# A change to a kernel

A Trainium2 kernel in Tile. Each change is traced through the code before it is run; then its result is given, and at the end why.

## The inputs

From the reference program:

~~~python
D_MODEL = 1024
BATCH = 1
SEQ = 256
DEPTH = 2
EPS = 1e-6
MLA_HEADS = 8
MLA_Q_LORA = 256
MLA_KV_LORA = 128
MLA_NOPE = 128
MLA_ROPE = 64
MLA_V = 128
MLA_QK = MLA_NOPE + MLA_ROPE
MLA_IN = MLA_Q_LORA + MLA_KV_LORA + MLA_ROPE
ROPE_THETA = 10000.0
Q_BLOCK = 128
MLSTM_HEADS = 8
MLSTM_V = D_MODEL // MLSTM_HEADS
MLSTM_QK = MLSTM_V // 2
MLSTM_QK_TOT = MLSTM_HEADS * MLSTM_QK
MLSTM_V_TOT = MLSTM_HEADS * MLSTM_V
MLSTM_IN = 2 * MLSTM_QK_TOT + MLSTM_V_TOT + D_MODEL + 2 * MLSTM_HEADS
MLSTM_CHUNK = 64
CONV_W = 4
GATE_CAP = 15.0
D_FF = 7 * D_MODEL // 2
N_EXPERTS = 8
TOP_K = 2
N_EVEN = (DEPTH + 1) // 2
N_ODD = DEPTH // 2
kernel_name = 'hybrid_mla_mlstm_moe_trunk'
~~~

The reference program's inputs, by name, type and shape:

~~~text
x: float32 [1, 256, 1024]
positions: int32 [1, 256]
norm_mix: float32 [2, 1024]
norm_ffn: float32 [2, 1024]
final_norm: float32 [1024]
mla_w_in: float32 [1, 1024, 448]
mla_q_norm: float32 [1, 256]
mla_w_qb: float32 [1, 256, 1536]
mla_kv_norm: float32 [1, 128]
mla_w_kvb: float32 [1, 128, 2048]
mla_w_out: float32 [1, 1024, 1024]
mlstm_w_in: float32 [1, 1024, 3088]
mlstm_conv_w: float32 [1, 4, 1024]
mlstm_conv_b: float32 [1, 1024]
mlstm_gate_b: float32 [1, 16]
mlstm_head_norm: float32 [1, 1024]
mlstm_w_out: float32 [1, 1024, 1024]
ffn_w_gate: float32 [1, 1024, 3584]
ffn_w_up: float32 [1, 1024, 3584]
ffn_w_down: float32 [1, 3584, 1024]
moe_router: float32 [1, 1024, 8]
moe_w_gate: float32 [1, 8, 1024, 3584]
moe_w_up: float32 [1, 8, 1024, 3584]
moe_w_down: float32 [1, 8, 3584, 1024]
~~~

## The kernel

This version passes the check below. Parts that the changes do not touch are left out, as marked.

~~~python
from contextlib import ExitStack
from functools import partial
import numpy as np
import concourse.bass as bass
import concourse.tile as tile
from concourse import mybir
from concourse.masks import make_identity
from concourse._compat import with_exitstack
F32 = mybir.dt.float32
F32R = mybir.dt.float32r
BF16 = mybir.dt.bfloat16
I32 = mybir.dt.int32
AF = mybir.ActivationFunctionType
OP = mybir.AluOpType
AX = mybir.AxisListType
P = 128
S = 256
NT = S // P
D = 1024
KB = D // P
EPS = 1e-6
HEADS = 8
Q_LORA, KV_LORA, NOPE, ROPE, VD = 256, 128, 128, 64, 128
QK = NOPE + ROPE
MLA_IN = Q_LORA + KV_LORA + ROPE
DFF = 3584
NCH = DFF // 512
NE = 8
MASKED = -1e30
SHIFT = 1000.0
TWO_PI = 6.283185307179586
NB_RAW = 9
NB_HI = 4
NB_LO = 4
AHEAD = 3
WARM1 = 0
PER = 1
POOL = 0
WARM2 = 2
FIRST = 2
SECOND = 3
T_LAG = 2
START0 = 5
START1 = 1
START2 = 6
START3 = 2
START4 = 4
EARLY = (4, 0, 0), (4, 0, 1), (0, 0, 0), (0, 0, 1)
def _parts_of_two_pi():
    parts, rest = [], TWO_PI
    for bits in (8, 8, 8):
        m, e = np.frexp(rest)
        piece = float(np.ldexp(np.floor(m * 2**bits), e - bits))
        parts.append(piece)
        rest -= piece
    parts.append(float(np.float32(rest)))
    return parts
@with_exitstack
def trunk(ctx: ExitStack, tc: tile.TileContext, out, rope_inv, x, positions, norm_mix, norm_ffn,
# ... lines 60 to 63 left out
    one = ctx.enter_context(tc.tile_pool(name="one", bufs=1))
    weights = ctx.enter_context(tc.tile_pool(name="weights", bufs=1))
    big = ctx.enter_context(tc.tile_pool(name="big", bufs=1))
    work = ctx.enter_context(tc.tile_pool(name="work", bufs=2))
    psum = ctx.enter_context(tc.tile_pool(name="psum", bufs=1, space=bass.MemoryType.PSUM))
    count = [0]
    def uniq(name):
        count[0] += 1
        return f"{name}_{count[0]}"
    def const(shape, dtype, name):
        return one.tile(shape, dtype, name=name, tag=name)
    def bigt(shape, dtype, name):
        return big.tile(shape, dtype, name=uniq(name), tag="big", bufs=6)
    SHARED = {"lat": "hid", "qr": "act", "rope_u": "ye_hi", "rope_v": "ye_lo", "pr": "act", "pT": "hid",
              "conv": "hid", "qks": "act", "y": "hid",
              "pack0": "hT_hi", "pack1": "hT_lo", "pack2": "ye_hi", "pos_i": "oh", "pos_f": "oh", "ang": "ohT", "turns": "ohT",
              "rows": "hT_hi", "rb": "oh", "g_rows": "oh", "nM": "ye_hi", "gr": "ohT", "Mr": "ohT"}
    def tmp(shape, dtype, name):
        tag = SHARED.get(name, name)
        return work.tile(shape, dtype, name=uniq(name), tag=tag, bufs={"act": 3, "junk": 1}.get(tag, 2))
    def ps(tag, shape, dtype=F32):
        return psum.tile(shape, dtype, name=uniq("ps_" + tag), tag=tag, bufs=4)
    def load(src, shape, key=None):
        if key in early:
            return early.pop(key)
        n = int(np.prod(shape[1:]))
        t = weights.tile([P, 2048], F32, name=uniq("raw"), tag="raw", bufs=NB_RAW)
        v = t[:, :n]
        if len(shape) == 3:
            v = v.rearrange("p (k c) -> p k c", k=shape[1])
        nc.sync.dma_start(v, src)
        return v
    early = {}
    held = []
    chores = []
    def load_early(src, key):
        early[key] = bigt([P] + list(src.shape[1:]), F32, "early")
        nc.gpsimd.dma_start(early[key], src)
    class Stream:
        def __init__(self):
            self.items, self.ready, self.later, self.at = [], [], [], 0
        def piece(self, src, shape, use, after=None, key=None):
            raw = []
            def get(j):
                if not raw:
                    raw.append(load(src, shape, key))
                v = raw[0]
                return split(v[:, 2 * j:2 * j + 2] if shape[1] == 4 else v[:, j])
            self.items.append((lambda: get(0), lambda w: use(0, w), None))
            self.items.append((lambda: get(1), lambda w: use(1, w), after))
        def fill(self, upto):
            while len(self.ready) < upto and self.at + len(self.ready) < len(self.items):
                self.ready.append(self.items[self.at + len(self.ready)][0]())
        def soon(self, n, f):
            self.later.append([n, f])
# ... lines 119 to 131 left out
    def split(v, sub=nc.vector):
        shape = list(v.shape)
        n = int(np.prod(shape[1:]))
        hi = weights.tile([P, 1024], F32R, name=uniq("whi"), tag="whi", bufs=NB_HI)[:, :n]
        lo = weights.tile([P, 1024], F32R, name=uniq("wlo"), tag="wlo", bufs=NB_LO)[:, :n]
        if len(shape) == 3:
            hi = hi.rearrange("p (k c) -> p k c", k=shape[1])
            lo = lo.rearrange("p (k c) -> p k c", k=shape[1])
        for _ in range(PER):
            if chores:
                chores.pop(0)()
        with ExitStack() as order:
            if held:
                for ins in held.pop(0):
                    order.enter_context(tc.issue_after(ins))
            nc.scalar.copy(hi, v)
            if sub:
                sub.tensor_sub(lo, v, hi.bitcast(F32))
        return hi, lo
    def mm3(o, l, r, start, stop):
        nc.tensor.matmul(o, l[0], r[0], start=start, stop=False)
        nc.tensor.matmul(o, l[0], r[1], start=False, stop=False)
        nc.tensor.matmul(o, l[1], r[0], start=False, stop=stop)
    def cols(w):
        return w.rearrange("(k p) c -> p k c", p=P)
    ident = const([P, P], F32, "ident")
    make_identity(nc, ident)
    xs = const([P, NT, D], F32, "xs")
# ... lines 160 to 162 left out
    PACKS = [("pack0", [(norm_mix[0:1].rearrange("l (b p) -> (l b) p", p=P), 8)]),
# ... lines 164 to 169 left out
    NCOL = 83
    COL_MIX0, COL_Q, COL_KV, COL_FFN, COL_MIX1, COL_CW, COL_CB, COL_HN = 0, 8, 10, 11, 27, 35, 67, 75
    packs = []
    def load_pack(i, queue):
        name, parts = PACKS[i]
        n = sum(rows for _, rows in parts)
        pack = tmp([n, P], F32, name)
        at_row = 0
        for src, rows in parts:
            queue.dma_start(pack[at_row:at_row + rows], src)
            at_row += rows
        packs.append((pack, n))
    load_pack(0, nc.scalar)
    pos_i = tmp([NT, P], I32, "pos_i")
    nc.gpsimd.dma_start(pos_i, positions.rearrange("o (b p) -> (o b) p", p=P))
    inv = const([P, ROPE // 2], F32, "inv")
    nc.scalar.dma_start(inv, rope_inv.to_broadcast([P, ROPE // 2]))
    raw_in = [load(cols(mla_w_in[0])[:, 4 * i:4 * i + 4], [P, 4, MLA_IN]) for i in range(2)]
    load_pack(1, nc.sync)
    raw_qb = [load(cols(mla_w_qb[0])[:, k], [P, HEADS * QK]) for k in range(2)]
    raw_kvb = load(mla_w_kvb[0], [P, HEADS * (NOPE + VD)])
    load_pack(2, nc.sync)
    gate_b = const([P, 2 * HEADS], F32, "gate_b")
    nc.gpsimd.dma_start(gate_b, mlstm_gate_b.to_broadcast([P, 2 * HEADS]))
    raw_g = const([P, KB, 2 * HEADS], F32, "raw_g")
    nc.sync.dma_start(raw_g, cols(mlstm_w_in[0])[:, :, 3072:3088])
    filler = const([P, 512], BF16, "filler")
    nc.vector.memset(filler, 1.0)
    def keep_warm(n):
        p = ps("b", [P, 512])
        for _ in range(n):
            nc.tensor.matmul(p, filler[:, :P], filler, start=True, stop=True)
    keep_warm(START0)
    identb = const([P, P], BF16, "identb")
    nc.gpsimd.tensor_copy(identb, ident)
    maskq = const([P, 3, P], BF16, "maskq")
    masks = const([P, 3, P], BF16, "masks")
    for m, sign in ((maskq, 1), (masks, -1)):
        nc.gpsimd.memset(m, 0.0)
        for b in (0, 2):
            nc.gpsimd.affine_select(out=m[:, b], in_=m[:, b], compare_op=OP.is_ge, fill=MASKED, base=0,
                                    pattern=[[-sign, P]], channel_multiplier=sign)
    upto = const([P, P], F32, "upto")
    nc.gpsimd.memset(upto, 1.0)
    nc.gpsimd.affine_select(out=upto, in_=upto, compare_op=OP.is_ge, fill=0.0, base=0,
                            pattern=[[1, P]], channel_multiplier=-1)
    ones = const([P, P], F32, "ones")
    nc.gpsimd.memset(ones, 1.0)
    beforeb = const([P, P], BF16, "beforeb")
    nc.gpsimd.memset(beforeb, 1.0)
    nc.gpsimd.affine_select(out=beforeb, in_=beforeb, compare_op=OP.is_gt, fill=0.0, base=0,
                            pattern=[[1, P]], channel_multiplier=-1)
    onesb = const([P, P], BF16, "onesb")
    nc.gpsimd.memset(onesb, 1.0)
    slots = const([P, S], F32, "slots")
    nc.gpsimd.iota(slots, pattern=[[1, S]], base=-int(SHIFT), channel_multiplier=0,
                   allow_small_or_imprecise_dtypes=True)
    earlier = const([P, NE, NE], F32, "earlier")
    nc.gpsimd.memset(earlier, 1.0)
    nc.gpsimd.affine_select(out=earlier, in_=earlier, compare_op=OP.is_gt, fill=0.0, base=0,
                            pattern=[[1, NE], [-1, NE]], channel_multiplier=0)
    R = 32 + HEADS
    gg = const([P, NT, R], F32, "gg")
# ... lines 233 to 238 left out
    def to_columns(i, c0):
        pack, n = packs[i]
        p = ps("b", [P, n])
        nc.tensor.transpose(p, pack, ident[:n, :n])
        nc.vector.tensor_copy(col[:, c0:c0 + n], p)
    def gain(i):
        return col[:, i:i + 1]
# ... lines 246 to 269 left out
    def rsqrt(ssq, scales, name):
        y, steps = rsqrt_steps(ssq, scales, name)
        for step in steps:
            step()
        return y
    def square_sum(src, acc):
        junk = tmp([P, 1024], BF16, "junk")[:, :int(np.prod(src.shape[1:]))]
        nc.scalar.activation(junk, src, AF.Square, accum_out=acc)
    class Turned:
        def __init__(self, gain0):
            self.gain0, self.p = gain0, {}
        def turn(self, b, h):
            for k in range(4 * h, 4 * h + 4):
                if b == 0 and k % 2 == 0:
                    self.p[k // 2] = ps("a", [P, 2, S])
                nc.tensor.transpose(self.p[k // 2][:, k % 2, b * P:(b + 1) * P], xs[:, b, k * P:(k + 1) * P], ident)
        def parts(self, h):
            if h == 0:
                self.pair = bigt([P, KB, S], F32R, "xT_hi"), bigt([P, KB, S], F32R, "xT_lo")
            for k in (4 * h, 4 * h + 2, 4 * h + 1, 4 * h + 3):
                last = gain_split(self.pair[0][:, k:k + 1], self.pair[1][:, k:k + 1], self.p[k // 2][:, k % 2:k % 2 + 1],
                           self.gain0 + k)
            held[:] = [[(), last], [(), held[-1] if held else (), last, last]][h]
        def done(self, b, h):
            if h == 1:
                for bb in range(NT):
                    self.turn(bb, b)
                self.parts(b)
            if (b, h) == (1, 1):
                self.ssq = tmp([P, NT], F32, "turned_s")
                for bb in range(NT):
                    square_sum(xs[:, bb], self.ssq[:, bb:bb + 1])
        def rsqrt(self, name):
            return rsqrt(self.ssq, [(0, NT, D)], name)
    def gain_split(hi, lo, t, i):
        n = t.shape[1]
        for j in range(n):
            first = nc.scalar.activation(hi[:, j], t[:, j], AF.Copy, scale=gain(i + j))
            second = nc.vector.scalar_tensor_tensor(lo[:, j], t[:, j], gain(i + j), hi[:, j].bitcast(F32),
                                                    op0=OP.mult, op1=OP.subtract)
        return first.ins, second.ins
    def tok(pair, k, b):
        return pair[0][:, k, b * P:(b + 1) * P], pair[1][:, k, b * P:(b + 1) * P]
    def at(pair, *idx):
        return pair[0][idx], pair[1][idx]
    def add_to_x(p, b, h):
        nc.vector.tensor_add(xs[:, b, h * 512:(h + 1) * 512], p, xs[:, b, h * 512:(h + 1) * 512])
    def in_order():
        return tc.manual_schedule(engines={nc.tensor.engine, nc.vector.engine, nc.scalar.engine})
    class Out:
        def __init__(self, w, done=None):
            self.w, self.done = w, done
            self.acc = {(b, h): ps("b", [P, 512]) for b in range(NT) for h in range(2)}
        def rows(self, i, pair, then=None):
            raw = load(cols(self.w)[:, 2 * i:2 * i + 2], [P, 2, D])
            wps = [split(raw[:, kk]) for kk in range(2)]
            if then:
                then()
            final = i == KB // 2 - 1
            order = [(kk, h, b) for kk in range(2) for h in range(2) for b in range(NT)]
            if final:
                order.sort(key=lambda o: o[1:])
            for kk, h, b in order:
                mm3(self.acc[b, h], tok(pair, kk, b), at(wps[kk], slice(None), slice(h * 512, h * 512 + 512)),
                    i + kk == 0, final and kk == 1)
                if final and kk == 1:
                    add_to_x(self.acc[b, h], b, h)
                    if self.done:
                        self.done(b, h)
    def rope_steps(dst, src, cb, sb, n, on=nc.vector):
        H = ROPE // 2
        cb = cb[:, None, :].to_broadcast([P, n, H])
        sb = sb[:, None, :].to_broadcast([P, n, H])
        steps = []
        for half, cu, cv, op in ((slice(0, H), cb, sb, on.tensor_sub), (slice(H, ROPE), sb, cb, on.tensor_add)):
            u = tmp([P, HEADS, H], F32, "rope_u")[:, :n]
            v = tmp([P, HEADS, H], F32, "rope_v")[:, :n]
            steps += [partial(on.tensor_mul, u, src[:, :, :H], cu),
                      partial(on.tensor_mul, v, src[:, :, H:], cv),
                      partial(op, dst[:, :, half], u, v)]
        return steps
    def rope(*args):
        for f in rope_steps(*args):
            f()
# ... lines 354 to 356 left out
    pos_f = tmp([NT, P], F32, "pos_f")
# ... lines 358 to 370 left out
    ang = tmp([P, NT, ROPE // 2], F32, "ang")
    turns = tmp([P, NT, ROPE // 2], F32, "turns")
# ... lines 373 to 378 left out
    for part in _parts_of_two_pi():
# ... lines 380 to 382 left out
    rx, more = rsqrt_steps(ssq, [(0, NT, D)], "mix0")
    steps += more
    def step(n=1):
        for _ in range(min(n, len(steps))):
            steps.pop(0)()
    aT = bigt([P, KB, S], F32R, "xT_hi"), bigt([P, KB, S], F32R, "xT_lo")
    def x_block(k):
        gain_split(aT[0][:, k:k + 1], aT[1][:, k:k + 1], x_p[k // 2][:, k % 2:k % 2 + 1], COL_MIX0 + k)
        step(2)
# ... lines 392 to 394 left out
    def in_split(i, sub=nc.vector):
        w = split(raw_in[i // 2][:, 2 * (i % 2):2 * (i % 2) + 2], sub)
        step(2)
        return w
    def in_products(i, w, b):
        for l, r in ((0, 0), (1, 0), (0, 1)):
            for kk in range(2):
                k = 2 * i + kk
                nc.tensor.matmul(proj[b][:, :MLA_IN], aT[l][:, k, b * P:(b + 1) * P], w[r][:, kk],
                                 start=k + l + r == 0, stop=k == KB - 1 and r == 1)
    def q_split(k, half, sub=nc.vector):
        return split(raw_qb[k][:, half * 4 * QK:(half + 1) * 4 * QK], sub)
    QSUB = nc.gpsimd, nc.gpsimd
# ... lines 408 to 420 left out
    nc.scalar.activation(cos, turns, AF.Sin, scale=-1.0, bias=half_pi)
# ... lines 422 to 430 left out
    def lat_squares(b):
        square_sum(proj[b][:, :Q_LORA], ssq[:, b:b + 1])
        square_sum(proj[b][:, Q_LORA:Q_LORA + KV_LORA], ssq[:, NT + b:NT + b + 1])
# ... lines 434 to 454 left out
    scale = QK ** -0.5
    cq = const([P, NT, 2, ROPE // 2], F32, "cq")
# ... lines 457 to 462 left out
    def lat_block(k):
        gain_split(cT_hi[:, k:k + 1], cT_lo[:, k:k + 1], lat_p[k % 2][:, k // 2:k // 2 + 1], COL_Q + k)
# ... lines 465 to 471 left out
    def q_rotary(wq4, b):
        p = ps("a", [P, 4, ROPE])
        for k in range(2):
            mm3(p, tok(cT, k, b), at(wq4[k], slice(None), slice(None), slice(NOPE, QK)), k == 0, k == 1)
        return p
    def by_head(wq):
        return [tuple(w.rearrange("p (h c) -> p h c", h=4) for w in wk) for wk in wq]
    qr_first = [q_rotary(by_head(wq_first), b) for b in range(NT)]
    rows = tmp([P, 2, S], F32, "rows")
# ... lines 481 to 494 left out
    def rotary_key():
        kr_p = ps("b", [P, S])
        for b in range(NT):
            kr = tmp([P, 2, ROPE], F32, "kr")
            cx = tmp([P, 2, ROPE // 2], F32, "cx")
            for i, table in enumerate((cos, sin)):
                nc.vector.tensor_scalar(cx[:, i], table[:, b], rx[:, b:b + 1], None, op0=OP.mult)
            rope(kr, lats[b][:, 384:].rearrange("p (n c) -> p n c", n=2), cx[:, 0], cx[:, 1], 2)
            nc.tensor.transpose(kr_p[:, b * P:(b + 1) * P], kr, ident)
        nc.scalar.copy(krT[:ROPE, 0], kr_p[:ROPE])
        nc.scalar.copy(krT[ROPE:, 1], kr_p[ROPE:])
    vt = bigt([P, NT, D], F32, "vt")
    probs, outs = [], []
    def attend(h, pr, q, k):
# ... lines 509 to 523 left out
        for b in range(NT):
            blk = slice(b, 2 * b + 1)
            nc.vector.tensor_scalar(pr[:, blk], pr[:, blk], sm[:, b:b + 1], None, op0=OP.mult)
    def heads_out(h2):
        o = ps("a", [P, 2, S])
        for j in range(2):
# ... lines 530 to 537 left out
        hi = tmp([P, 2, S], F32R, "hT_hi")
        lo = tmp([P, 2, S], F32R, "hT_lo")
# ... lines 540 to 586 left out
    out_mla = Out(mla_w_out[0], x_ffn.done)
    for h2 in range(HEADS // 2):
        if h2 >= 2:
            outs.append(heads_out(h2))
        if h2:
            out_mla.rows(h2 - 1, outs[h2 - 1])
    with in_order():
        out_mla.rows(HEADS // 2 - 1, outs[-1])
    def ffn_gains():
        gains = []
        for h in range(2):
            gains.append(tmp([P, 512], F32, ("ye_hi", "ye_lo")[h]))
            nc.gpsimd.dma_start(gains[h], norm_ffn[1:2, h * 512:(h + 1) * 512].to_broadcast([P, 512]))
        return gains
    def router_pair(g):
        t = bigt([P, 2, D], F32, "wr")
        nc.gpsimd.dma_start(t, router_rows[None, 2 * g:2 * g + 2].to_broadcast([P, 2, D]))
        return t
    def times_ffn_gain(t, gains):
        for h in range(2):
            part = slice(h * 512, (h + 1) * 512)
            nc.gpsimd.tensor_mul(t[:, :, part], t[:, :, part], gains[h][:, None, :].to_broadcast([P, 2, 512]))
    def dot(acc, a, b):
        junk = tmp([P, 1024], BF16, "junk")
        nc.vector.tensor_tensor_reduce(junk, a, b, 1.0, 0.0, OP.mult, OP.add, acc)
    wr = [router_pair(g) for g in range(NE // 2)]
    gains = ffn_gains()
    for t in wr:
        times_ffn_gain(t, gains)
    wo_wr = const([P, KB, NE], F32, "wo_wr")
    x_wr = const([P, NT, NE], F32, "x_wr")
    w_out_piece = {}
    def out_dot(k, e):
        if k % 2 == 0 and e == 0:
            w_out_piece[0] = load(cols(mlstm_w_out[0])[:, k:k + 2], [P, 2, D])
        dot(wo_wr[:, k, e:e + 1], w_out_piece[0][:, k % 2], wr[e // 2][:, e % 2])
    chores += [partial(out_dot, k, e) for k in range(KB) for e in range(NE)]
    class Chunk:
        def __init__(self, aT, r, nb, wg, wu, wd, c, down, before):
            self.nb, self.wd, self.c, self.down = nb, wd, c, down
            self.hid = []
            act = []
            for which, w in enumerate((wg, wu)):
                p = [ps("a", [P, 512]) for _ in range(nb)]
                for i in range(2):
                    raw = load(cols(w)[:, 4 * i:4 * i + 4, c * 512:(c + 1) * 512], [P, 4, 512])
                    for k2 in range(2):
                        wp = split(raw[:, 2 * k2:2 * k2 + 2])
                        for b in range(nb):
                            for kk in range(2):
                                k = 4 * i + 2 * k2 + kk
                                mm3(p[b], tok(aT, k, b), at(wp, slice(None), kk), k == 0, k == KB - 1)
                for b in range(nb):
                    if which == 0:
                        a = tmp([P, 512], F32, "act")
                        nc.scalar.activation(a, p[b], AF.Silu, scale=r[:, b:b + 1])
                        act.append(a)
                    else:
                        hid = tmp([P, 512], F32, "hid")
                        nc.vector.scalar_tensor_tensor(hid, p[b], r[:, b:b + 1], act[b], op0=OP.mult, op1=OP.mult)
                        self.hid.append(hid)
                if which == 0 and before:
                    before.transposed()
        def transposed(self, tags=("hT_hi", "hT_lo")):
            self.parts = parts = []
            for b in range(self.nb):
                t = ps("a", [P, 4, P])
                for j in range(4):
                    nc.tensor.transpose(t[:, j], self.hid[b][:, j * P:(j + 1) * P], ident)
                hi = tmp([P, 4, P], F32R, tags[0])
                lo = tmp([P, 4, P], F32R, tags[1])
                nc.scalar.copy(hi, t)
                nc.vector.tensor_sub(lo, t, hi.bitcast(F32))
                parts.append((hi, lo))
        def finish(self, i):
            k = 4 * self.c + 2 * i
            raw = load(cols(self.wd)[:, k:k + 2], [P, 2, D])
            self.down(self.c, i, self.parts, [split(raw[:, kk]) for kk in range(2)])
# ... lines 665 to 667 left out
    x_mix = Turned(COL_MIX1)
    def dense_down(c, i, parts, wps):
        final = c == NCH - 1 and i == 1
        order = [(kk, h, b) for kk in range(2) for h in range(2) for b in range(NT)]
        if final:
            order.sort(key=lambda o: o[1:])
        for kk, h, b in order:
# ... lines 675 to 682 left out
    last = None
    for c in range(NCH):
        ch = Chunk(aT, r, NT, ffn_w_gate[0], ffn_w_up[0], ffn_w_down[0], c, dense_down, last)
        if last:
# ... lines 687 to 689 left out
            last.finish(1)
        last = ch
    last.finish(0)
    with in_order():
        last.finish(1)
    while chores:
        chores.pop(0)()
    aT = x_mix.pair
    w1 = mlstm_w_in[0]
    wg = weights.tile([P, KB, 2, 2 * HEADS], F32R, name=uniq("whi"), tag="whi", bufs=NB_HI)
    nc.scalar.copy(wg[:, :, 0], raw_g)
    nc.vector.tensor_sub(wg[:, :, 1], raw_g, wg[:, :, 0].bitcast(F32))
    qk = bigt([P, KB, S], F32, "qk")
    def by_channel(piece):
        p2 = [ps("a", [P, 2, S]) for _ in range(2)]
        for i in range(2):
            raw = load(cols(w1)[:, 4 * i:4 * i + 4, piece * 512:(piece + 1) * 512], [P, 4, 512])
            for k2 in range(2):
                wp = split(raw[:, 2 * k2:2 * k2 + 2])
                for j in range(4):
                    for kk in range(2):
                        k = 4 * i + 2 * k2 + kk
                        mm3(p2[j // 2][:, j % 2], at(wp, slice(None), kk, slice(j * P, (j + 1) * P)),
                            at(aT, slice(None), k), k == 0 and j % 2 == 0, k == KB - 1 and j % 2 == 1)
        return p2
    def convolved(c, p):
        src = tmp([P, S], F32, "qks")
        nc.vector.tensor_mul(src, p, rb)
        cv = tmp([P, S], F32, "conv")
        nc.scalar.activation(cv, src, AF.Identity, scale=gain(COL_CW + 3 * 8 + c), bias=gain(COL_CB + c))
        on = nc.vector
        for d in range(1, 4):
            on.scalar_tensor_tensor(cv[:, d:], src[:, :S - d], gain(COL_CW + (3 - d) * 8 + c), cv[:, d:],
                                    op0=OP.mult, op1=OP.add)
        nc.scalar.activation(qk[:, c], cv, AF.Silu)
    def x_dot(b, e):
        dot(x_wr[:, b, e:e + 1], xs[:, b], wr[e // 2][:, e % 2])
    gains = ffn_gains()
    def again(g):
        wr[g] = router_pair(g)
        times_ffn_gain(wr[g], gains)
    chores += [partial(x_dot, b, e) for e in range(4) for b in range(NT)]
    chores[4:4] = [partial(again, 2)]
    chores += [partial(again, 3)]
    chores += [partial(x_dot, b, e) for e in range(4, 8) for b in range(NT)]
    pq = by_channel(0)
    rx = x_mix.rsqrt("mix1")
    rb_p = ps("b", [P, S])
    for b in range(NT):
        nc.tensor.matmul(rb_p[:, b * P:(b + 1) * P], rx[:, b:b + 1].to_broadcast([P, P]), ident, start=True, stop=True)
    rb = tmp([P, S], F32, "rb")
    nc.scalar.copy(rb, rb_p)
    G = 2 * HEADS
    rows_p = ps("b", [2 * G, S])
# ... lines 744 to 747 left out
    g_rows = tmp([2 * G, S], F32, "g_rows")
# ... lines 749 to 757 left out
    nc.scalar.activation(gl, gl, AF.Tanh, scale=1.0 / 15.0)
# ... lines 759 to 773 left out
    gr = tmp([R, S], F32, "gr")
    nc.vector.tensor_copy(gr, gp)
    Mr = tmp([R, S], F32, "Mr")
    nc.vector.tensor_tensor_scan(Mr, gr, gr, 0.0, op0=OP.max, op1=OP.max)
    nM = tmp([R, 3, P], F32R, "nM")
# ... lines 779 to 791 left out
    pq = by_channel(1)
    def by_token(c0):
        pv = [ps("a", [P, 512]) for _ in range(NT)]
        for i in range(2):
            raw = load(cols(w1)[:, 4 * i:4 * i + 4, c0:c0 + 512], [P, 4, 512])
            for k2 in range(2):
                wp = split(raw[:, 2 * k2:2 * k2 + 2])
                for b in range(NT):
                    for kk in range(2):
                        k = 4 * i + 2 * k2 + kk
                        mm3(pv[b], tok(aT, k, b), at(wp, slice(None), kk), k == 0, k == KB - 1)
        return pv
    while chores:
        chores.pop(0)()
    wo_pair = const([P, KB, 2, NE], F32R, "wo_pair")
    nc.scalar.copy(wo_pair[:, :, 0], wo_wr)
    nc.vector.tensor_sub(wo_pair[:, :, 1], wo_wr, wo_pair[:, :, 0].bitcast(F32))
    vx = bigt([P, NT, HEADS, VD + 1], F32, "vx")
    nc.gpsimd.memset(vx[:, :, :, VD:], 1.0)
    for piece in range(2):
        pv = by_token(1024 + piece * 512)
        if piece == 0:
            for c in range(4):
                convolved(4 + c, pq[c // 2][:, c % 2])
        else:
            nc.scalar.activation(floor, floor, AF.Exp)
        for b in range(NT):
            nc.scalar.activation(vx[:, b, 4 * piece:4 * piece + 4, :VD], pv[b].rearrange("p (h c) -> p h c", h=4),
                                 AF.Copy, scale=rx[:, b:b + 1])
    wts = [bigt([P, 4, 3, P], F32, "wts") for _ in range(2)]
    for h in range(HEADS):
        e = ps("b", [P, 3, P])
        ef = e.rearrange("p a c -> p (a c)")
        nc.tensor.matmul(ef, identb, masks.rearrange("p a c -> p (a c)"), start=True, stop=False)
        nc.tensor.matmul(ef, pick[:, h:h + 1].to_broadcast([R, P]), nM.rearrange("p a c -> p (a c)"),
                         start=False, stop=True)
        ex = tmp([P, 3, P], F32, "pr")
        nc.scalar.activation(ex[:, 0:2], e[:, 0:2], AF.Exp, bias=gg[:, 0, h:h + 1])
        nc.scalar.activation(ex[:, 2], e[:, 2], AF.Exp, bias=gg[:, 1, h:h + 1])
        s = ps("b", [P, 3, P])
        part = slice((h % 2) * 64, (h % 2) * 64 + 64)
# ... lines 833 to 839 left out
    for h in range(HEADS):
# ... lines 841 to 850 left out
        hm.append(wt[:, 0:2])
        nc.vector.tensor_copy(hm[h], n[:, :, :VD])
    nc.vector.reciprocal(den, den)
    nc.vector.tensor_mul(hsq, hsq, den)
    nc.vector.tensor_mul(hsq, hsq, den)
    r = rsqrt(hsq, [(0, NT * HEADS, VD)], "head")
    nc.vector.tensor_mul(r, r, den)
    og = bigt([P, NT, D], F32, "og")
    for piece in range(2):
        pv = by_token(2048 + piece * 512)
        for b in range(NT):
            nc.scalar.activation(og[:, b, piece * 512:(piece + 1) * 512], pv[b], AF.Sigmoid, scale=rx[:, b:b + 1])
    for e, c, i in EARLY[:3]:
        load_early(cols(moe_w_down[0, e])[:, 4 * c + 2 * i:4 * c + 2 * i + 2], (e, c, i))
    x_gain = bigt([P, NT, D], F32, "x_gain")
    ssq_h = const([P, 2, NT], F32, "ssq_h")
    lg = const([P, NT, NE], F32, "lg")
    gt = const([P, NT, NE, NE], F32, "gt")
    eq = const([P, NT, NE, NE], F32, "eq")
    rank = const([P, NT, NE], F32, "rank")
    sel = const([P, NT, NE], BF16, "sel")
    slot = const([P, NT, NE], F32, "slot")
    gains = ffn_gains()
    def times_gain(b, h):
        part = slice(h * 512, (h + 1) * 512)
        nc.vector.tensor_mul(x_gain[:, b, part], xs[:, b, part], gains[h])
    def square(b, h):
        square_sum(xs[:, b, h * 512:(h + 1) * 512], ssq_h[:, h, b:b + 1])
    def compare():
        full = [P, NE, NE]
        for b in range(NT):
            other = lg[:, b][:, None, :].to_broadcast(full)
            mine = lg[:, b][:, :, None].to_broadcast(full)
            nc.vector.tensor_tensor(gt[:, b], other, mine, op=OP.is_gt)
            nc.vector.tensor_tensor(eq[:, b], other, mine, op=OP.is_equal)
            nc.vector.tensor_mul(eq[:, b], eq[:, b], earlier)
        nc.vector.tensor_add(gt, gt, eq)
        nc.vector.tensor_reduce(rank, gt, axis=AX.X, op=OP.add)
        nc.vector.tensor_scalar(sel, rank, 2.0, None, op0=OP.is_lt)
    l_rows = ps("a", [2 * NE, S])
    def logit_rows(i, pair):
        for j in range(2):
            k = 2 * i + j
            for n in range(2):
                nc.tensor.matmul(l_rows, wo_pair[:, k].rearrange("p a e -> p (a e)"), pair[n][:, j],
                                 start=k + n == 0, stop=k == KB - 1 and n == 1)
    def logit_copy():
        l_sb.append(tmp([2 * NE, S], F32, "g_rows"))
        nc.scalar.copy(l_sb[0], l_rows)
    l_sb, l_p, pp = [], [], []
    def logits():
        l_p.append(ps("a", [P, NT, 2, NE]))
        for b in range(NT):
            nc.tensor.transpose(l_p[0][:, b].rearrange("p a c -> p (a c)"), l_sb[0][:, b * P:(b + 1) * P],
                                ident[:2 * NE, :2 * NE])
        nc.vector.tensor_add(lg, x_wr, l_p[0][:, :, 0])
        nc.vector.tensor_add(lg, lg, l_p[0][:, :, 1])
        compare()
    def places():
        pp.append(ps("a", [P, 3, NE]))
        p = pp[0]
        nc.tensor.matmul(p[:, 0], beforeb, sel[:, 0], start=True, stop=True)
        nc.tensor.matmul(p[:, 1], onesb, sel[:, 0], start=True, stop=False)
        nc.tensor.matmul(p[:, 1], beforeb, sel[:, 1], start=False, stop=True)
        nc.tensor.matmul(p[:, 2], onesb, sel[:, 0], start=True, stop=False)
        nc.tensor.matmul(p[:, 2], onesb, sel[:, 1], start=False, stop=True)
        nc.vector.scalar_tensor_tensor(slot, sel, -SHIFT, p[:, 0:2], op0=OP.mult, op1=OP.add)
        ohs.append(one_hot(0, 0))
    ohs = []
    def one_hot(e, base):
        oh = tmp([P, NT, P], F32, "oh")
        for b in range(NT):
            nc.vector.tensor_scalar(oh[:, b], slots[:, base:base + P], slot[:, b, e:e + 1], None, op0=OP.is_equal)
        return oh
    def to_experts(b, h):
        times_gain(b, h)
        square(b, h)
        (logits, places, None, None)[2 * h + b] and (logits, places, None, None)[2 * h + b]()
    out_mlstm = Out(mlstm_w_out[0], to_experts)
    before = None
    for h2 in range(HEADS // 2):
        t = ps("a", [P, 2, S])
        y = tmp([P, 2, NT, VD], F32, "y")
        for j in range(2):
            h = 2 * h2 + j
            for b in range(NT):
                nc.vector.scalar_tensor_tensor(y[:, j, b], hm[h][:, b], r[:, 2 * h + b:2 * h + b + 1],
                                               og[:, b, h * VD:(h + 1) * VD], op0=OP.mult, op1=OP.mult)
                nc.tensor.transpose(t[:, j, b * P:(b + 1) * P], y[:, j, b], ident)
        hi = tmp([P, 2, S], F32R, "hT_hi")
        lo = tmp([P, 2, S], F32R, "hT_lo")
        gain_split(hi, lo, t, COL_HN + 2 * h2)
        if before:
            out_mlstm.rows(h2 - 1, before)
        before = hi, lo
        logit_rows(h2, before)
    tokens, act, hid, hT, acc, frow = {}, {}, {}, {}, {}, []
    def expert_chunk(e, c):
        chunk = slice(c * 512, (c + 1) * 512)
        for w, after in ((moe_w_gate, gated), (moe_w_up, upped)):
            p = []
            for i in range(2):
                moe.piece(cols(w[0, e])[:, 4 * i:4 * i + 4, chunk], [P, 4, 512], partial(inner, e, i, p),
                          partial(after, e, c, p) if i else None)
    def inner(e, i, p, j, w):
        if i + j == 0:
            p.append(ps("a", [P, 512]))
        xg = tokens[e][0]
        for kk in range(2):
            k = 4 * i + 2 * j + kk
            mm3(p[0], (xg[:, 0, k], xg[:, 1, k]), at(w, slice(None), kk), k == 0, k == KB - 1)
    def gated(e, c, p):
        act[e, c] = tmp([P, 512], F32, "act")
        nc.scalar.activation(act[e, c], p[0], AF.Silu, scale=tokens[e][2])
        if c == 3 and e + 1 < NE:
            oh = one_hot(e + 1, 0)
            pair = bigt([P, 2, KB, P], F32R, "xg")
            for k4 in range(2):
                moe.soon(2 + 2 * k4, partial(gather, oh, pair, k4))
            moe.soon(6, lambda: tokens.update({e + 1: (pair, by_slot(oh, F32R), scales(oh))}))
        elif c == 3:
            frow.append(bigt([P, D], F32, "frow"))
            nc.gpsimd.dma_start(frow[0], final_norm[None, :].to_broadcast([P, D]))
# ... lines 974 to 976 left out
        def transposed():
            t = ps("a", [P, 4, P])
            for j in range(4):
                nc.tensor.transpose(t[:, j], h[:, j * P:(j + 1) * P], ident)
            hi = tmp([P, 4, P], F32R, "hT_hi")
            lo = tmp([P, 4, P], F32R, "hT_lo")
            nc.scalar.copy(hi, t)
            nc.vector.tensor_sub(lo, t, hi.bitcast(F32))
            hT[e, c] = hi, lo
        moe.soon(T_LAG, transposed)
    def expert_down(e, c):
        for i in range(2):
            moe.piece(cols(moe_w_down[0, e])[:, 4 * c + 2 * i:4 * c + 2 * i + 2], [P, 2, D], partial(outer, e, c, i),
                      partial(summed, e) if i and c == NCH - 1 else None, (e, c, i))
    def outer(e, c, i, j, w):
        k = 2 * i + j
        for h in range(2):
            if c + k == 0:
                acc[h] = ps("b", [P, 512])
            mm3(acc[h], at(hT[e, c], slice(None), k), at(w, slice(None), slice(h * 512, h * 512 + 512)),
                c + k == 0, c == NCH - 1 and k == 3)
# ... lines 998 to 1013 left out
    def scatter(e, h, b, ye):
        ohT = tokens[e][1]
        p = ps("b", [P, 512])
        for n, part in enumerate(ye):
            nc.tensor.matmul(p, ohT[:, b * P:(b + 1) * P], part, start=n == 0, stop=n == 1)
        xo = xs[:, b, h * 512:(h + 1) * 512]
        nc.vector.scalar_tensor_tensor(xo, p, cw[:, b, e:e + 1], xo, op0=OP.mult, op1=OP.add)
    moe = Stream()
    for e in range(NE):
        for c in range(NCH):
            expert_chunk(e, c)
            if e + c:
                expert_down(*((e, c - 1) if c else (e - 1, NCH - 1)))
    expert_down(NE - 1, NCH - 1)
    for e, c, i in EARLY[3:]:
        load_early(cols(moe_w_down[0, e])[:, 4 * c + 2 * i:4 * c + 2 * i + 2], (e, c, i))
    region = ExitStack()
    region.enter_context(in_order())
    logit_copy()
    out_mlstm.rows(HEADS // 2 - 1, before, partial(moe.fill, FIRST))
    is1 = const([P, NT, NE], F32, "is1")
    is2 = const([P, NT, NE], F32, "is2")
    top = const([P, 2, NT], F32, "top")
    tt = const([P, NT, NE], F32, "tt")
    cw = const([P, NT, NE], F32, "cw")
    most = const([P, 1], F32, "most")
    over = const([1, 1], I32, "over")
    def two_best():
        nc.vector.tensor_scalar(is2, rank, 1.0, None, op0=OP.is_equal)
        nc.vector.tensor_reduce(top[:, 0], lg, axis=AX.X, op=OP.max)
        nc.vector.tensor_mul(tt, lg, is2)
        nc.vector.tensor_reduce(most, pp[0][:, 2], axis=AX.X, op=OP.max)
        nc.vector.tensor_reduce(top[:, 1], tt, axis=AX.X, op=OP.add)
    def their_weights():
        nc.vector.tensor_sub(top[:, 1], top[:, 1], top[:, 0])
        nc.vector.tensor_scalar(is1, rank, 0.0, None, op0=OP.is_equal)
        nc.vector.tensor_scalar(over, most[0:1], float(P), None, op0=OP.is_gt)
        nc.vector.tensor_mul(top[:, 1], top[:, 1], r)
        nc.scalar.activation(top[:, 0], top[:, 1], AF.Sigmoid, scale=-1.0)
        nc.scalar.activation(top[:, 1], top[:, 1], AF.Sigmoid)
    def combine_weights():
        for b in range(NT):
            nc.vector.tensor_scalar(cw[:, b], is1[:, b], top[:, 0, b:b + 1], None, op0=OP.mult)
        for b in range(NT):
            nc.vector.scalar_tensor_tensor(cw[:, b], is2[:, b], top[:, 1, b:b + 1], cw[:, b], op0=OP.mult, op1=OP.add)
    def by_slot(oh, dtype):
        ohT = tmp([P, S], dtype, "ohT")
        t = ps("a", [P, S])
        for b in range(NT):
            nc.tensor.transpose(t[:, b * P:(b + 1) * P], oh[:, b], ident)
        nc.scalar.copy(ohT, t)
        return ohT
    def scales(oh):
        p = ps("a", [P, 1])
        for b in range(NT):
            nc.tensor.matmul(p, oh[:, b], r[:, b:b + 1], start=b == 0, stop=b == NT - 1)
        scale = tmp([P, 1], F32, "scale")
        nc.vector.tensor_copy(scale, p)
        return scale
    def gathered(oh, k4):
        t = ps("a", [P, 4, P])
        for b in range(NT):
            for j in range(4):
                k = 4 * k4 + j
                nc.tensor.matmul(t[:, j], x_gain[:, b, k * P:(k + 1) * P], oh[:, b],
                                 start=b + j == 0, stop=b == NT - 1 and j == 3)
        return t
    def gather(oh, pair, k4):
        t = gathered(oh, k4)
        hi, lo = pair[:, 0, 4 * k4:4 * k4 + 4], pair[:, 1, 4 * k4:4 * k4 + 4]
        nc.scalar.copy(hi, t)
        nc.vector.tensor_sub(lo, t, hi.bitcast(F32))
    oh = ohs[0]
# ... lines 1087 to 1090 left out
    pair = bigt([P, 2, KB, P], F32R, "xg")
# ... lines 1092 to 1146 left out
        for h, part in enumerate(halves):
# ... lines 1148 to 1154 left out
        for part in halves:
            nc.sync.dma_start(ov[:, b, part], xg[:, b, part])
_INS = ["x", "positions", "norm_mix", "norm_ffn", "final_norm", "mla_w_in", "mla_q_norm", "mla_w_qb",
# ... lines 1158 to 1160 left out
def kernel(**inputs):
# ... lines 1162 to 1167 left out
    args = {"rope_inv": nc.dram_tensor("rope_inv_dram", inv.shape, F32, kind="ExternalInput").ap()}
    for name in _INS:
        a = np.ascontiguousarray(inputs[name])
        arrays[f"{name}_dram"] = a
        args[name] = nc.dram_tensor(f"{name}_dram", a.shape, mybir.dt.from_np(a.dtype), kind="ExternalInput").ap()
    rows = np.ascontiguousarray(np.swapaxes(inputs["moe_router"][0], 0, 1))
    arrays["router_rows_dram"] = rows
    args["router_rows"] = nc.dram_tensor("router_rows_dram", rows.shape, F32, kind="ExternalInput").ap()
    args["out"] = nc.dram_tensor("out_dram", (1, S, D), F32, kind="ExternalOutput").ap()
# ... lines 1177 to 1181 left out
~~~

## The check

Each version is built for the chip and then run in the instruction-level simulator with its race detector on. The run must end, and the outputs must be finite and agree with the reference within bounds. A version can fail by a data race, a semaphore race, a deadlock, NaN or inf, wrong values, a read of memory that it has not written, or a refusal by the build. The simulator fills memory that was never written with NaN and refuses most reads of bytes that still belong to an earlier tile. Tile gives a tile its slot at its first write; tiles of one tag take their slots in the order in which the code first writes them, while other ready work may be reordered; a deadlock over slots is found when the kernel is built.

## Change 1, to the kernel above

~~~diff
--- before.py
+++ after.py
@@ -29,12 +29,15 @@
 MASKED = -1e30
 SHIFT = 1000.0
 TWO_PI = 6.283185307179586
-NB_RAW = 9
+NB_RAW = 10
 NB_HI = 4
 NB_LO = 4
 AHEAD = 3
 WARM1 = 0
 PER = 1
+AT0 = 4
+AT1 = 6
+AT2 = 4
 POOL = 0
 WARM2 = 2
 FIRST = 2
@@ -45,7 +48,7 @@
 START2 = 6
 START3 = 2
 START4 = 4
-EARLY = (4, 0, 0), (4, 0, 1), (0, 0, 0), (0, 0, 1)
+EARLY = (4, 0, 0), (4, 0, 1), (0, 1, 1), (6, 0, 0)
 def _parts_of_two_pi():
     parts, rest = [], TWO_PI
     for bits in (8, 8, 8):
@@ -76,11 +79,11 @@
         return big.tile(shape, dtype, name=uniq(name), tag="big", bufs=6)
     SHARED = {"lat": "hid", "qr": "act", "rope_u": "ye_hi", "rope_v": "ye_lo", "pr": "act", "pT": "hid",
               "conv": "hid", "qks": "act", "y": "hid",
-              "pack0": "hT_hi", "pack1": "hT_lo", "pack2": "ye_hi", "pos_i": "oh", "pos_f": "oh", "ang": "ohT", "turns": "ohT",
-              "rows": "hT_hi", "rb": "oh", "g_rows": "oh", "nM": "ye_hi", "gr": "ohT", "Mr": "ohT"}
+              "pack0": "hT_hi", "pack1": "hT_lo", "pack2": "ye_hi", "pos_i": "oh", "pos_f": "slots", "ang": "ohT", "turns": "ohT",
+              "gt": "oh", "eq": "ohT", "raw_g": "ohT", "rg": "ohT", "kr": "ohT", "cx": "oh", "rows": "hT_hi", "rb": "slots", "g_rows": "oh", "nM": "ye_hi", "gr": "ohT", "Mr": "ohT"}
     def tmp(shape, dtype, name):
         tag = SHARED.get(name, name)
-        return work.tile(shape, dtype, name=uniq(name), tag=tag, bufs={"act": 3, "junk": 1}.get(tag, 2))
+        return work.tile(shape, dtype, name=uniq(name), tag=tag, bufs={"junk": 1, "oh": 1, "slots": 1}.get(tag, 2))
     def ps(tag, shape, dtype=F32):
         return psum.tile(shape, dtype, name=uniq("ps_" + tag), tag=tag, bufs=4)
     def load(src, shape, key=None):
@@ -191,14 +194,12 @@
     load_pack(2, nc.sync)
     gate_b = const([P, 2 * HEADS], F32, "gate_b")
     nc.gpsimd.dma_start(gate_b, mlstm_gate_b.to_broadcast([P, 2 * HEADS]))
-    raw_g = const([P, KB, 2 * HEADS], F32, "raw_g")
-    nc.sync.dma_start(raw_g, cols(mlstm_w_in[0])[:, :, 3072:3088])
-    filler = const([P, 512], BF16, "filler")
-    nc.vector.memset(filler, 1.0)
+    onesb = const([P, P], BF16, "onesb")
+    nc.vector.memset(onesb, 1.0)
     def keep_warm(n):
         p = ps("b", [P, 512])
         for _ in range(n):
-            nc.tensor.matmul(p, filler[:, :P], filler, start=True, stop=True)
+            nc.tensor.matmul(p, onesb, onesb[:, None, :].to_broadcast([P, 4, P]), start=True, stop=True)
     keep_warm(START0)
     identb = const([P, P], BF16, "identb")
     nc.gpsimd.tensor_copy(identb, ident)
@@ -219,11 +220,6 @@
     nc.gpsimd.memset(beforeb, 1.0)
     nc.gpsimd.affine_select(out=beforeb, in_=beforeb, compare_op=OP.is_gt, fill=0.0, base=0,
                             pattern=[[1, P]], channel_multiplier=-1)
-    onesb = const([P, P], BF16, "onesb")
-    nc.gpsimd.memset(onesb, 1.0)
-    slots = const([P, S], F32, "slots")
-    nc.gpsimd.iota(slots, pattern=[[1, S]], base=-int(SHIFT), channel_multiplier=0,
-                   allow_small_or_imprecise_dtypes=True)
     earlier = const([P, NE, NE], F32, "earlier")
     nc.gpsimd.memset(earlier, 1.0)
     nc.gpsimd.affine_select(out=earlier, in_=earlier, compare_op=OP.is_gt, fill=0.0, base=0,
@@ -320,16 +316,18 @@
         def __init__(self, w, done=None):
             self.w, self.done = w, done
             self.acc = {(b, h): ps("b", [P, 512]) for b in range(NT) for h in range(2)}
-        def rows(self, i, pair, then=None):
+        def weights(self, i):
             raw = load(cols(self.w)[:, 2 * i:2 * i + 2], [P, 2, D])
-            wps = [split(raw[:, kk]) for kk in range(2)]
-            if then:
-                then()
+            return [split(raw[:, kk]) for kk in range(2)]
+        def rows(self, i, pair, wps=None, between={}):
+            wps = wps or self.weights(i)
             final = i == KB // 2 - 1
             order = [(kk, h, b) for kk in range(2) for h in range(2) for b in range(NT)]
             if final:
                 order.sort(key=lambda o: o[1:])
-            for kk, h, b in order:
+            for n, (kk, h, b) in enumerate(order):
+                if n in between:
+                    between[n]()
                 mm3(self.acc[b, h], tok(pair, kk, b), at(wps[kk], slice(None), slice(h * 512, h * 512 + 512)),
                     i + kk == 0, final and kk == 1)
                 if final and kk == 1:
@@ -592,34 +590,34 @@
             out_mla.rows(h2 - 1, outs[h2 - 1])
     with in_order():
         out_mla.rows(HEADS // 2 - 1, outs[-1])
-    def ffn_gains():
-        gains = []
-        for h in range(2):
-            gains.append(tmp([P, 512], F32, ("ye_hi", "ye_lo")[h]))
-            nc.gpsimd.dma_start(gains[h], norm_ffn[1:2, h * 512:(h + 1) * 512].to_broadcast([P, 512]))
-        return gains
+    rows_at = ctx.enter_context(tc.tile_pool(name="rows_at", bufs=1, space=bass.MemoryType.DRAM))
+    gain_router = rows_at.tile([NE, D], F32, name="gain_router")
+    rg = tmp([NE * KB, 2, P], F32, "rg")
+    nc.gpsimd.dma_start(rg[:, 0], router_rows.rearrange("e (k q) -> (e k) q", q=P))
+    for e in range(NE):
+        nc.gpsimd.dma_start(rg[e * KB:(e + 1) * KB, 1], norm_ffn[1].rearrange("(k q) -> k q", q=P))
+    nc.gpsimd.tensor_mul(rg[:, 0], rg[:, 0], rg[:, 1])
+    nc.gpsimd.dma_start(gain_router.rearrange("e (k q) -> (e k) q", q=P), rg[:, 0])
     def router_pair(g):
-        t = bigt([P, 2, D], F32, "wr")
-        nc.gpsimd.dma_start(t, router_rows[None, 2 * g:2 * g + 2].to_broadcast([P, 2, D]))
-        return t
-    def times_ffn_gain(t, gains):
-        for h in range(2):
-            part = slice(h * 512, (h + 1) * 512)
-            nc.gpsimd.tensor_mul(t[:, :, part], t[:, :, part], gains[h][:, None, :].to_broadcast([P, 2, 512]))
+        return gain_router[None, 2 * g:2 * g + 2].to_broadcast([P, 2, D])
     def dot(acc, a, b):
         junk = tmp([P, 1024], BF16, "junk")
         nc.vector.tensor_tensor_reduce(junk, a, b, 1.0, 0.0, OP.mult, OP.add, acc)
-    wr = [router_pair(g) for g in range(NE // 2)]
-    gains = ffn_gains()
-    for t in wr:
-        times_ffn_gain(t, gains)
-    wo_wr = const([P, KB, NE], F32, "wo_wr")
+    wr = []
+    for g in range(NE // 2):
+        wr.append(bigt([P, 2, D], F32, "wr"))
+        nc.gpsimd.dma_start(wr[g], router_pair(g))
+    wo_wr = one.tile([P, KB, NE], F32, name="wo_wr", tag="maskq")
     x_wr = const([P, NT, NE], F32, "x_wr")
-    w_out_piece = {}
+    piece = []
     def out_dot(k, e):
         if k % 2 == 0 and e == 0:
-            w_out_piece[0] = load(cols(mlstm_w_out[0])[:, k:k + 2], [P, 2, D])
-        dot(wo_wr[:, k, e:e + 1], w_out_piece[0][:, k % 2], wr[e // 2][:, e % 2])
+            piece[:] = [load(cols(mlstm_w_out[0])[:, k:k + 2], [P, 2, D])]
+        dot(wo_wr[:, k, e:e + 1], piece[0][:, k % 2], wr[e // 2][:, e % 2])
+    def x_dot(b, e):
+        if e % 2 == 0 and b == 0:
+            piece[:] = [load(router_pair(e // 2), [P, 2, D])]
+        dot(x_wr[:, b, e:e + 1], xs[:, b], piece[0][:, e % 2])
     chores += [partial(out_dot, k, e) for k in range(KB) for e in range(NE)]
     class Chunk:
         def __init__(self, aT, r, nb, wg, wu, wd, c, down, before):
@@ -696,6 +694,8 @@
         chores.pop(0)()
     aT = x_mix.pair
     w1 = mlstm_w_in[0]
+    raw_g = tmp([P, KB, 2 * HEADS], F32, "raw_g")
+    nc.gpsimd.dma_start(raw_g, cols(w1)[:, :, 3072:3088])
     wg = weights.tile([P, KB, 2, 2 * HEADS], F32R, name=uniq("whi"), tag="whi", bufs=NB_HI)
     nc.scalar.copy(wg[:, :, 0], raw_g)
     nc.vector.tensor_sub(wg[:, :, 1], raw_g, wg[:, :, 0].bitcast(F32))
@@ -722,16 +722,6 @@
             on.scalar_tensor_tensor(cv[:, d:], src[:, :S - d], gain(COL_CW + (3 - d) * 8 + c), cv[:, d:],
                                     op0=OP.mult, op1=OP.add)
         nc.scalar.activation(qk[:, c], cv, AF.Silu)
-    def x_dot(b, e):
-        dot(x_wr[:, b, e:e + 1], xs[:, b], wr[e // 2][:, e % 2])
-    gains = ffn_gains()
-    def again(g):
-        wr[g] = router_pair(g)
-        times_ffn_gain(wr[g], gains)
-    chores += [partial(x_dot, b, e) for e in range(4) for b in range(NT)]
-    chores[4:4] = [partial(again, 2)]
-    chores += [partial(again, 3)]
-    chores += [partial(x_dot, b, e) for e in range(4, 8) for b in range(NT)]
     pq = by_channel(0)
     rx = x_mix.rsqrt("mix1")
     rb_p = ps("b", [P, S])
@@ -801,22 +791,21 @@
                         k = 4 * i + 2 * k2 + kk
                         mm3(pv[b], tok(aT, k, b), at(wp, slice(None), kk), k == 0, k == KB - 1)
         return pv
-    while chores:
-        chores.pop(0)()
-    wo_pair = const([P, KB, 2, NE], F32R, "wo_pair")
+    wo_pair = one.tile([P, KB, 2, NE], F32R, name="wo_pair", tag="cq")
     nc.scalar.copy(wo_pair[:, :, 0], wo_wr)
     nc.vector.tensor_sub(wo_pair[:, :, 1], wo_wr, wo_pair[:, :, 0].bitcast(F32))
     vx = bigt([P, NT, HEADS, VD + 1], F32, "vx")
     nc.gpsimd.memset(vx[:, :, :, VD:], 1.0)
-    for piece in range(2):
-        pv = by_token(1024 + piece * 512)
-        if piece == 0:
+    for piece_of_v in range(2):
+        pv = by_token(1024 + piece_of_v * 512)
+        if piece_of_v == 0:
             for c in range(4):
                 convolved(4 + c, pq[c // 2][:, c % 2])
+            chores += [partial(x_dot, b, e) for e in range(NE) for b in range(NT)]
         else:
             nc.scalar.activation(floor, floor, AF.Exp)
         for b in range(NT):
-            nc.scalar.activation(vx[:, b, 4 * piece:4 * piece + 4, :VD], pv[b].rearrange("p (h c) -> p h c", h=4),
+            nc.scalar.activation(vx[:, b, 4 * piece_of_v:4 * piece_of_v + 4, :VD], pv[b].rearrange("p (h c) -> p h c", h=4),
                                  AF.Copy, scale=rx[:, b:b + 1])
     wts = [bigt([P, 4, 3, P], F32, "wts") for _ in range(2)]
     for h in range(HEADS):
@@ -856,21 +845,27 @@
     r = rsqrt(hsq, [(0, NT * HEADS, VD)], "head")
     nc.vector.tensor_mul(r, r, den)
     og = bigt([P, NT, D], F32, "og")
-    for piece in range(2):
-        pv = by_token(2048 + piece * 512)
-        for b in range(NT):
-            nc.scalar.activation(og[:, b, piece * 512:(piece + 1) * 512], pv[b], AF.Sigmoid, scale=rx[:, b:b + 1])
+    for h in range(2):
+        pv = by_token(2048 + h * 512)
+        for b in range(NT):
+            nc.scalar.activation(og[:, b, h * 512:(h + 1) * 512], pv[b], AF.Sigmoid, scale=rx[:, b:b + 1])
     for e, c, i in EARLY[:3]:
         load_early(cols(moe_w_down[0, e])[:, 4 * c + 2 * i:4 * c + 2 * i + 2], (e, c, i))
     x_gain = bigt([P, NT, D], F32, "x_gain")
     ssq_h = const([P, 2, NT], F32, "ssq_h")
     lg = const([P, NT, NE], F32, "lg")
-    gt = const([P, NT, NE, NE], F32, "gt")
-    eq = const([P, NT, NE, NE], F32, "eq")
+    gt = tmp([P, NT, NE, NE], F32, "gt")
+    eq = tmp([P, NT, NE, NE], F32, "eq")
     rank = const([P, NT, NE], F32, "rank")
     sel = const([P, NT, NE], BF16, "sel")
     slot = const([P, NT, NE], F32, "slot")
-    gains = ffn_gains()
+    slots = tmp([P, S], F32, "slots")
+    nc.gpsimd.iota(slots, pattern=[[1, S]], base=-int(SHIFT), channel_multiplier=0,
+                   allow_small_or_imprecise_dtypes=True)
+    gains = []
+    for h in range(2):
+        gains.append(tmp([P, 512], F32, ("ye_hi", "ye_lo")[h]))
+        nc.gpsimd.dma_start(gains[h], norm_ffn[1:2, h * 512:(h + 1) * 512].to_broadcast([P, 512]))
     def times_gain(b, h):
         part = slice(h * 512, (h + 1) * 512)
         nc.vector.tensor_mul(x_gain[:, b, part], xs[:, b, part], gains[h])
@@ -894,8 +889,9 @@
             for n in range(2):
                 nc.tensor.matmul(l_rows, wo_pair[:, k].rearrange("p a e -> p (a e)"), pair[n][:, j],
                                  start=k + n == 0, stop=k == KB - 1 and n == 1)
-    def logit_copy():
-        l_sb.append(tmp([2 * NE, S], F32, "g_rows"))
+        if i < HEADS // 2 - 1:
+            return
+        l_sb.append(tmp([2 * NE, S], F32, "act"))
         nc.scalar.copy(l_sb[0], l_rows)
     l_sb, l_p, pp = [], [], []
     def logits():
@@ -925,9 +921,8 @@
     def to_experts(b, h):
         times_gain(b, h)
         square(b, h)
-        (logits, places, None, None)[2 * h + b] and (logits, places, None, None)[2 * h + b]()
     out_mlstm = Out(mlstm_w_out[0], to_experts)
-    before = None
+    ys = []
     for h2 in range(HEADS // 2):
         t = ps("a", [P, 2, S])
         y = tmp([P, 2, NT, VD], F32, "y")
@@ -940,10 +935,11 @@
         hi = tmp([P, 2, S], F32R, "hT_hi")
         lo = tmp([P, 2, S], F32R, "hT_lo")
         gain_split(hi, lo, t, COL_HN + 2 * h2)
-        if before:
-            out_mlstm.rows(h2 - 1, before)
-        before = hi, lo
-        logit_rows(h2, before)
+        ys.append((hi, lo))
+        if h2 < HEADS // 2 - 1:
+            logit_rows(h2, ys[h2])
+        if 0 < h2 < HEADS // 2 - 1:
+            out_mlstm.rows(h2 - 1, ys[h2 - 1])
     tokens, act, hid, hT, acc, frow = {}, {}, {}, {}, {}, []
     def expert_chunk(e, c):
         chunk = slice(c * 512, (c + 1) * 512)
@@ -1029,8 +1025,11 @@
         load_early(cols(moe_w_down[0, e])[:, 4 * c + 2 * i:4 * c + 2 * i + 2], (e, c, i))
     region = ExitStack()
     region.enter_context(in_order())
-    logit_copy()
-    out_mlstm.rows(HEADS // 2 - 1, before, partial(moe.fill, FIRST))
+    nearly = out_mlstm.weights(HEADS // 2 - 2)
+    last = out_mlstm.weights(HEADS // 2 - 1)
+    moe.fill(FIRST)
+    out_mlstm.rows(HEADS // 2 - 2, ys[-2], nearly, {AT0: partial(logit_rows, HEADS // 2 - 1, ys[-1]), AT1: logits})
+    out_mlstm.rows(HEADS // 2 - 1, ys[-1], last, {AT2: places})
     is1 = const([P, NT, NE], F32, "is1")
     is2 = const([P, NT, NE], F32, "is2")
     top = const([P, 2, NT], F32, "top")
~~~

### Trace

**Step 1. Inventory, in diff order.**
- Constants: NB_RAW 9→10; AT0=4, AT1=6, AT2=4; EARLY's last two keys become (0,1,1) and (6,0,0).
- SHARED/tmp: pos_f and rb go to "slots"; gt and cx to "oh"; eq, raw_g, rg and kr to "ohT". Bufs: act 3→2, oh 2→1, slots 1.
- raw_g and filler constants removed; onesb moved up and used by keep_warm; slots const removed.
- Out: `weights(i)` separated from `rows`; `then` replaced by `between`.
- Router: DRAM tile gain_router, rg, new wr loads, wo_wr on tag "maskq", x_dot loading raw tiles.
- raw_g loaded later through gpsimd; `again` chores and one drain loop removed.
- wo_pair on tag "cq"; the x_dot chores appended in the v loop.
- gt, eq, slots and gains made as tmp tiles.
- logit_rows absorbs the copy to l_sb (tag "act"); to_experts loses logits and places.
- mLSTM loop: rows(2) and the last logit_rows move out.
- Region: weights(2), weights(3), `moe.fill(FIRST)`, rows(2) with two calls between, rows(3) with places.

**Step 2. keep_warm.** The moving operand is onesb broadcast to [P,4,P], so 512 columns into a [P,512] fp32 tile, one bank. The memset on VectorE precedes the first matmul in code. bf16 operands read from SBUF are legal. Closed.

**Step 3. Space.** Growth is one raw tile, 2048·4 = 8192 B. Savings: filler 1024, raw_g 512, gt 512, eq 512, wo_wr 256, wo_pair 512, one act slot 2048, one oh slot 1024, kr 1024, cx 512, together 7936 B. slots and rg add nothing net. The net is +256 B. Several constants are in omitted lines, so the total cannot be formed; this stays a small open risk.

**Step 4. Router through DRAM.** Who writes gain_router before it is read? rg[:,0] takes 64 rows of 128 from router_rows, rg[:,1] takes eight copies of the 8×128 gains. The gpsimd product is SBUF to SBUF on 64 partitions. The row index e·8+k matches on both sides. The final DMA fills all 8×1024 values. The reads go through the same tracked tile, so Tile supplies the completion wait that the Trainium skill's DMA page demands between a write and a dependent read. Closed.

**Step 5. wo_wr and wo_pair slots.** maskq holds 3·128·2 = 768 B against 256 B; cq holds 2·2·32·4 = 512 B against 8·2·8·4 = 512 B. Their earlier users belong to the MLA part; the uses in attend and nearby are partly omitted. out_dot runs after that part in code, and the remaining `while chores` after the dense layer drains any of the 64 out_dot calls still left before wo_pair reads wo_wr. No conflict in the printed lines.

**Step 6. x_dot counts.** Sixteen chores are appended after by_token at piece_of_v=0. Pops: 4 splits at piece_of_v=1, 8 for og, 2 for rows(0), 2 for rows(1), giving 16. The list is therefore empty on entering the region. xs is first changed by add_to_x in the final rows, so the dots see the old xs. Each pair load occurs at even e, b=0, before its four readers. Closed.

**Step 7. Big slots.** Six exist. In the dense layer: aT 2 and wr 4. The next xT pair takes aT's slots once the last gate/up products finish. Later: four early tiles, x_gain and xg0 make six. Expert 1's pair is written from c=3 of expert 0; (0,1,1) is consumed by down(0,1) before that. Then (4,0,0), (4,0,1), (6,0,0), x_gain, xg0, xg1 make six, and xg2 waits only for expert 0. Tight, but no cycle in the printed lines.

**Step 8. Single-slot tags.** "slots": pos_f, rb, then slots; rb's last printed reader is convolved(7), before the iota. "oh": pos_i, cx, g_rows, gt, one_hot; gt is reduced before places writes the one-hot. For act, the dense chunk holds two tiles, b=0 and b=1, which fits two slots. Use in attend is partly omitted. Closed as far as printed.

**Step 9. Weight slots in the region.** How many split tiles must be live? whi has `bufs=NB_HI` = 4 and wlo 4. Inside `region.enter_context(in_order())`, which covers TensorE, VectorE and ScalarE, the code traces:
- nearly: `split` twice, whi tiles W0, W1.
- last: `split` twice, W2, W3.
- `moe.fill(FIRST)`, FIRST = 2: fill loops while len(ready) < 2, each item being one `get`, one split: W4, W5.

The passing version had two splits for rows(3) plus two from fill, exactly four. Now there are six before the first matmul of the region. Is six a problem in itself? With order kept per engine, TensorE can run ahead to release W0, so the count alone does not decide it.

**Step 10. Following rows(2).** It is not final, so the order is kk outer: n=0..3 read nearly[0] = W0, n=4..7 read nearly[1] = W1. After n=3, W0 is free and ScalarE's copy into W4 can run. Copy W5 needs a second free slot. W2 and W3 are read only by rows(3). W1 is last read at n=7. So W5's copy waits for TensorE's n=7.

**Step 11. What stands before n=7 on TensorE?** At n=4, `logit_rows(3)` issues matmuls reading ys[-1] and wo_pair, both ready; then `nc.scalar.copy(l_sb[0], l_rows)` joins ScalarE's order, behind the copies into W4 and W5, since fill was traced earlier. At n=6, `logits` issues `nc.tensor.transpose(... l_sb[0] ...)` before mm3 number 6. These transposes need that l_sb copy.

The loop: copy to W5 waits for W1's release; W1's release waits for mm3 n=6 and n=7; these follow the transposes of logits on TensorE; the transposes wait for the l_sb copy; the l_sb copy follows the copy to W5 on ScalarE. It is a closed cycle.

**Step 12. Can anything break it?** Could the l_sb copy overtake? The region includes `nc.scalar.engine`, so no. Could the transposes be postponed? `nc.tensor.engine` is included too. If the order instead held across the three engines jointly, W4 itself would precede every matmul of rows(2) and be stuck sooner. Could chores or held edges matter? chores is empty; held could only add edges. A PSUM shortage is not involved.

**Step 13. The other call.** places at n=4 of rows(3) reads sel after compare. Its matmuls to p[:,0..2] are each completed before the next group starts in that bank. Nothing there matters if the region cannot be scheduled.

**Step 14. Weighing.** The certain fault is the slot cycle of steps 9 to 11, independent of timing and met while the build allocates slots. The +256 B of step 3 is only possible and unproven. The forecast is a deadlock over the whi/wlo slots, reported at build.

Verdict before the run: it deadlocks (chance of passing: 5 in 100).

### Result

The version deadlocked.

~~~text
DeadlockException: Deadlock detected!
Tile whi_849_4029 (needed by I-4031, InstTensorCopy from kernel.py::150) is waiting for a slot of tag 'whi' of pool 'weights' (bufs=4); all of that tag's slots are held by whi_839_4009, whi_842_4015, whi_844_4019, whi_847_4025.
Tile raw_928_4418 (needed by I-4419, InstDMACopy from kernel.py::97) is waiting for a slot of tag 'raw' of pool 'weights' (bufs=10); all of that tag's slots are held by raw_846_4023, raw_863_4155, raw_876_4210, raw_881_4242, raw_888_4267, raw_893_4289, raw_900_4314, raw_908_4345, raw_915_4370, raw_920_4392.
If the tiles on a line above must be live at the same time, raise bufs= for their tag or give some of them another tag.
  line 1176, in kernel: with tile.TileContext(nc) as tc:
~~~

## Trying a fix

Steps 9 to 11 found it. whi_849, wanted by I-4031, is W5; whi_839 is W1, whi_842 and whi_844 are W2 and W3, whi_847 is W4. raw_928 queues behind raw_846, whose second split cannot finish. The fill must follow the l_sb copy in ScalarE's order.

~~~diff
--- before.py
+++ after.py
@@ -1028,6 +1028,6 @@
     nearly = out_mlstm.weights(HEADS // 2 - 2)
     last = out_mlstm.weights(HEADS // 2 - 1)
+    out_mlstm.rows(HEADS // 2 - 2, ys[-2], nearly, {AT0: partial(logit_rows, HEADS // 2 - 1, ys[-1]), AT1: logits})
     moe.fill(FIRST)
-    out_mlstm.rows(HEADS // 2 - 2, ys[-2], nearly, {AT0: partial(logit_rows, HEADS // 2 - 1, ys[-1]), AT1: logits})
     out_mlstm.rows(HEADS // 2 - 1, ys[-1], last, {AT2: places})
     is1 = const([P, NT, NE], F32, "is1")
~~~

With the fill after rows(2), the copies into W4 and W5 wait only for matmuls already traced, and the l_sb copy stands before both. Rows(3) keeps W2 and W3, so four whi and four wlo slots suffice. No tile or byte is added. What remains is a second fault hidden so far: the net 256 B of step 3, or an omitted use of a merged tag such as maskq, cq or act. Chance of passing: 84 in 100.

The patched version passed the check.

The pass confirms the cycle of steps 9 to 11, and that no second fault stood behind it in this build; it was not run on a chip. The patch cures the fault. It gives up splitting W4 ahead of the `l_sb` copy. "The fill must follow" is too strict. By the code only the copy into W5 closes the cycle, so at `NB_HI = 4` the one into W4 may stay ahead. A fifth `whi` slot, space permitting, or tracing the transposes of `logits` after n=7 would also break the cycle. None of these was tested.

## Why change 1 failed

The deciding rule comes from the order of the code inside `in_order()`: a copy that waits for a slot holds back every later ScalarE instruction, so it may not stand ahead of one on which the matmul that frees the slot depends. Before the change, `then()` also filled ahead of the matmuls, but 2 + 2 = 4 splits fitted the four slots, and `logit_copy()` was traced first.

On a chip. The build stops while the instructions are being ordered, so no program exists and nothing reaches a chip.

The trace in hindsight. Steps 9 to 11 decided it, and they hold. The message names whi and raw, not the wlo of step 14. Step 12's case of a joint order is not what occurred: W4 did obtain a slot, as the per-engine reading says. The patched version's pass settles step 3's +256 B, the early-tile count of step 7 and step 8's single-slot tags for this build. Steps 5 and 8 leaned in part on left-out lines, as they said. Step 7 has the next xT pair wait for aT's slots. By the printed lines it need not: the 64 `out_dot` calls, one per split, are used up in chunk 5, so the four wr slots are free earlier. That slip does not touch the verdict.

To carry over. When a prefetch is placed ahead of matmuls in a `manual_schedule` region, count the split tiles against `bufs`. If they do not all fit, check whether a matmul that must free a slot waits, directly or through calls inserted between matmuls, on any instruction queued behind the prefetch on the prefetch's engine, here ScalarE.
